# Two-layer FFN and mixer network followed by adaptively modulated blocks

A Trainium2 kernel in Tile, and a series of changes to it. Each change is traced through the code, then its result is given.

The kernel keeps the token rows in `xs` and runs `block1`: for each of two layers an `ffn1`, a `mixer1` and a second `ffn1`, all unrolled in Python. `load_w` brings an fp32 weight tile in by DMA and splits it into `hi` and `lo` float32r parts on the Scalar and Vector engines, and the Tensor engine sums the products of the parts in PSUM. The pools `wraw`, `whi` and `wlo` have three slots each, and the PSUM pools `fa` and `fb` hold the gate, up and down sums of `ffn1`. Beside this work, `tick` advances a generator of `ada` steps, which prepares `modc` and `rows` for the modulated blocks that follow. Tile orders readers and writers of each tile, and `after` adds an explicit order where two accumulation groups share a bank.

## The inputs

The reference program's inputs, by name, type and shape:

~~~text
x: float32 [1, 256, 1024]
positions: int32 [1, 256]
ffn1_norm: float32 [2, 1024]
ffn1_gate: float32 [2, 1024, 2816]
ffn1_up: float32 [2, 1024, 2816]
ffn1_down: float32 [2, 2816, 1024]
mix_norm: float32 [2, 1024]
w_in: float32 [2, 1024, 2304]
pool_w: float32 [2, 4, 64, 64]
pool_scale: float32 [2, 256]
conv_w: float32 [2, 31, 256]
conv_b: float32 [2, 256]
conv_ln_g: float32 [2, 256]
conv_ln_b: float32 [2, 256]
w_out: float32 [2, 1024, 1024]
ffn2_norm: float32 [2, 1024]
ffn2_gate: float32 [2, 1024, 2816]
ffn2_up: float32 [2, 1024, 2816]
ffn2_down: float32 [2, 2816, 1024]
final_norm: float32 [1024]
c_2: float32 [1, 1024]
ctx_2: float32 [1, 256, 1024]
c_ctx_2: float32 [1024]
w_ada_2: float32 [2, 1024, 6144]
b_ada_2: float32 [2, 6144]
norm_g_2: float32 [2, 4, 1024]
w_in_ab_2: float32 [1, 1024, 2560]
a_w_s_2: float32 [1, 4, 128, 128]
a_b_s_2: float32 [1, 4, 128]
a_v_g_2: float32 [1, 512]
b_rpb_2: float32 [1, 8, 15, 31]
w_out_ab_2: float32 [1, 1024, 1024]
w_qkv_c_2: float32 [1, 1024, 1536]
c_q_g_2: float32 [1, 64]
c_k_g_2: float32 [1, 64]
w_out_c_2: float32 [1, 1024, 1024]
w_up_2: float32 [2, 1024, 5632]
conv_w_2: float32 [2, 3, 5632]
conv_b_2: float32 [2, 5632]
w_down_2: float32 [2, 2816, 1024]
~~~

## The kernel

This version passes the check below. Parts that the changes do not touch are left out, as marked.

~~~python
import math
from contextlib import ExitStack
import numpy as np
import concourse.bass as bass
import concourse.tile as tile
from concourse import mybir
F32 = mybir.dt.float32
F32R = mybir.dt.float32r
I32 = mybir.dt.int32
AF = mybir.ActivationFunctionType
ALU = mybir.AluOpType
AX = mybir.AxisListType
PSUM = bass.MemoryType.PSUM
NOSYNC = mybir.DependencyInfo(mybir.DependencyClass.NoSync, mybir.DependencyReason.DATA)
D, DFF, S = 1024, 2816, 256
KD, KF = D // 128, DFF // 128
NEG = -1e30
NPOOL, PRB = 8, 3
NMM, NSP, NPY = 2, 3, 1
NHOLD = 2
HK, KM = 1, 1
KN = 20
EM = 6
RA, RB = 0.27, 2.4
SCALE = 0.125
RSQRT = (0.27405939, -4.24202642, 5.26542766, -0.903489949, 1.70681203)
TWO_PI = 2.0 * math.pi
def _const_tables():
    col = {}
    parts = []
    def put(name, arr):
        arr = np.asarray(arr, np.float32).reshape(128, -1)
        o = sum(p.shape[1] for p in parts)
        col[name] = (o, o + arr.shape[1])
        parts.append(arr)
    put("ident", np.eye(128))
# ... lines 37 to 55 left out
def _rpb_index():
    q, k = np.arange(256)[:, None], np.arange(256)[None, :]
    r, qc, kr, kc = q // 64, q % 64, k // 64, k % 64
    c0 = np.clip(qc - 8, 0, 48)
    inside = (kc >= c0) & (kc < c0 + 16)
    idx = (kr - r + 7) * 31 + (kc - qc + 15)
    return np.where(inside, idx, 15 * 31)
def _cols(v):
    v = np.asarray(v)
    return np.ascontiguousarray(v.reshape(-1, 128).T)
def _fm(w, n0, n1):
    w = np.asarray(w)[:, n0:n1]
    return w.reshape(-1, 128, (n1 - n0) // 256, 256).transpose(2, 1, 0, 3)
def _tm(w, n0, n1, width=512):
    w = np.asarray(w)[:, n0:n1]
    return w.reshape(-1, 128, (n1 - n0) // width, width).transpose(2, 1, 0, 3)
_QKV = ((256, 768), (1024, 1536), (768, 1024), (1536, 1792))
# ... lines 73 to 94 left out
    def put(name, arr):
        o = sum(p.shape[1] for p in parts)
        col[name] = (o, o + arr.shape[1])
        parts.append(arr)
# ... lines 99 to 109 left out
_PLAIN = ["final_norm", "w_ada_2", "b_ada_2", "norm_g_2", "a_b_s_2", "c_q_g_2", "c_k_g_2"]
def build(tc, a, out, col, ccol, stop=99):
    nc = tc.nc
    V, A, P, T = nc.vector, nc.scalar, nc.gpsimd, nc.tensor
    with ExitStack() as ctx:
        _build(ctx, tc, nc, V, A, P, T, a, out, col, ccol, stop)
def _build(ctx, tc, nc, V, A, P, T, a, out, col, ccol, stop):
    def pool(name, bufs, space=None, stack=None, side=None):
        kw = dict(space=space) if space is not None else {}
        if side is not None:
            kw["side"] = side
        return (stack or ctx).enter_context(tc.tile_pool(name=name, bufs=bufs, reuse_waits="tile", **kw))
    const = pool("const", 1)
    wraw = pool("wraw", 3)
    whi = pool("whi", 3)
    wlo = pool("wlo", 3)
    res = pool("res", 1)
    small = pool("small", 3)
    small.tile([128, 24], F32, name="pad", bufs=1)
    pool("padr", 1, side="right").tile([128, 24], F32, name="padr")
    pn = pool("pn", 2)
    tp = pool("tp", 2, PSUM)
    xs = res.tile([128, 2, D], F32, name="xs")
    xc = res.tile([128, 2, D], F32, name="xc")
    cst = const.tile([128, a["consts"].shape[1]], F32, name="cst")
    par = const.tile([128, a["params"].shape[1]], F32, name="par")
    nc.sync.dma_start(cst[:, :128], a["consts"][:, :128])
    for h in range(2):
        for tt in range(2):
            nc.sync.dma_start(xs[:, tt, h * 512:(h + 1) * 512],
                              a["x"][tt * 128:(tt + 1) * 128, h * 512:(h + 1) * 512])
    nc.sync.dma_start(par[:, :16], a["params"][:, :16])
    junk = res.tile([128, 512], F32, name="junk")
    xx = res.tile([128, KD, 2, 512], F32R, name="xT")
    xT = [xx[:, :, i] for i in range(2)]
    def C(name):
        lo, hi = ccol[name]
        return cst[:, lo:hi]
    def pcol(name, i):
        lo, _ = col[name]
        return par[:, lo + i:lo + i + 1]
    ident = C("ident")
    last_lo = []
    last_rsqrt = []
    hold = []
    def load_w(src, split=2):
        srcs = src if isinstance(src, list) else [src]
        k, n = sum(x.shape[1] for x in srcs), srcs[0].shape[2]
        raw = wraw.tile([128, 2048], F32, name="raw")[:, :k * n].rearrange("p (k n) -> p k n", n=n)
        k0 = 0
        for x in srcs:
            nc.sync.dma_start(raw[:, k0:k0 + x.shape[1]], x)
            k0 += x.shape[1]
        hi = whi.tile([128, 2048], F32R, name="hi")[:, :k * n].rearrange("p (k n) -> p k n", n=n)
        lo = wlo.tile([128, 2048], F32R, name="lo")[:, :k * n].rearrange("p (k n) -> p k n", n=n)
        step = -(-k // split)
        behind = hold.pop(0) if hold else ()
        for k0 in range(0, k, step):
            s = slice(k0, min(k, k0 + step))
            f = A.activation(hi[:, s], raw[:, s], AF.Copy)
            e = V.tensor_tensor(lo[:, s], raw[:, s], hi[:, s].bitcast(F32), op=ALU.subtract)
            for x, y in zip((f, e), behind):
                after(x, y)
        last_lo[:] = [e]
        return hi, lo
    def mm3(ps, l, r, li, ri, start, stop):
        lh, ll = l[0][li], l[1][li]
        rh, rl = r[0][ri], r[1][ri]
        f = T.matmul(ps, lh, rh, start=start, stop=False, skip_group_check=True)
        T.matmul(ps, lh, rl, start=False, stop=False, skip_group_check=True)
        e = T.matmul(ps, ll, rh, start=False, stop=stop, skip_group_check=True)
        return f, e
    def after(first, last):
        tc.add_manual_dep(first.ins, last.ins.name, NOSYNC, reason="groups of one bank in turn")
    def split(hi, lo, src, scale=None):
        return (A.activation(hi, src, AF.Copy),
                V.tensor_tensor(lo, src, hi.bitcast(F32), op=ALU.subtract))
    def rsqrt(v, n, root=1.0):
        y, t, u, w = (small.tile([128, n], F32, name=f"rs{i}", tag=f"rs{i}_{n}") for i in range(4))
# ... lines 189 to 200 left out
    def rstd(ssum, n, count, eps):
        v = small.tile([128, n], F32, name="rv", tag=f"rv{n}")
        V.tensor_scalar(v, ssum, count * eps, None, op0=ALU.add)
        return rsqrt(v, n, math.sqrt(count))
    def sumsq(tts):
        ss = small.tile([128, 4, 2], F32, name="ss")
        for tt in tts:
            for h in range(2):
                A.activation(junk, xs[:, tt, h * 512:(h + 1) * 512], AF.Square,
                             accum_out=ss[:, tt, h:h + 1])
        return ss
    def rms_cols(ss, t0, nt):
        v = small.tile([128, nt], F32, name="ssv", tag=f"ssv{nt}")
        V.scalar_tensor_tensor(v, ss[:, t0:t0 + nt, 0], D * 1e-6, ss[:, t0:t0 + nt, 1],
                               op0=ALU.add, op1=ALU.add)
        return rsqrt(v, nt, math.sqrt(D))
    class Norm1:
        def __init__(self, gname, l):
            self.gain, self.l = gname, l
            self.ss, self.done = None, 0
        def half(self):
            h, self.done = self.done, self.done + 1
            if h == 0:
                self.ss = small.tile([128, 2, 2], F32, name="ssp")
# ... lines 225 to 227 left out
            for k in range(4 * h, 4 * h + 4, 2):
                ps = tp.tile([128, 2, 256], F32, name="xtp", tag="tp")
# ... lines 230 to 239 left out
        def finish(self):
            while self.done < 2:
                self.half()
            r = rms_cols(self.ss, 0, 2)
            pr = tp.tile([128, 256], F32, name="prb", tag="tp")
            for tt in range(2):
                T.matmul(pr[:, tt * 128:(tt + 1) * 128], r[:, tt:tt + 1].to_broadcast([128, 128]), ident,
                         start=True, stop=True)
            rb = pn.tile([128, 256], F32, name="rb", tag="dg")
            A.activation(rb, pr, AF.Copy)
            return r, rb
    def fm_pair(mm, w, mcols, n, name):
        ps = mm.tile([128, 2, n], F32, name=name, tag="mm")
        last = None
        for j in range(2):
            for k in range(KD):
                f, e = mm3(ps[:, j], w, xT, (slice(None), k, slice(j * 128, (j + 1) * 128)),
                           (slice(None), k, slice(0, n)), k == 0, k == KD - 1)
                if k == 0 and last is not None:
                    after(f, last)
            last = e
        return ps
    def fm_both(mm, w, name):
        ps = mm.tile([128, 2, 2, 256], F32, name=name, tag="mm")
        for j in range(2):
            js = slice(j * 128, (j + 1) * 128)
            for k in range(KD):
                T.matmul(ps[:, j], w[0][:, k, js], xx[:, k, :, 0:256], start=k == 0, stop=False,
                         skip_group_check=True)
                T.matmul(ps[:, j, 0], w[1][:, k, js], xx[:, k, 0, 0:256], start=False, stop=k == KD - 1,
                         skip_group_check=True)
        return ps
    def ffn1(norm, nxt, wg, wu, wd, l, after_mixer, nside=0, early=None, between=None):
        with ExitStack() as st:
            work = pool("fwork", 2, stack=st, side="right")
            hp = pool("fh", 1, stack=st, side="right")
            banks = [pool(n, b, PSUM, st) for n, b in (("fa", 1), ("fb", 2))]
            turn = iter((banks[:1] if after_mixer else []) + (banks[1:] * 2 + banks[:1]) * 8)
            side_steps(6)
            r, rb = norm.finish()
            rh = small.tile([128, 2], F32, name="rh")
            V.tensor_scalar(rh, r, 0.5, None, op0=ALU.mult)
            hT = [hp.tile([128, KF, 256], F32R, name=n) for n in ("hTh", "hTl")]
            for m in range(0, KF, 2):
                cg = load_w(wg[m // 2])
                cu = load_w(wu[m // 2])
                if early is not None and m in (0, EM):
                    next(early)
                pg = fm_both(next(turn), cg, "pg")
                pu = fm_both(next(turn), cu, "pu")
                g = work.tile([128, 2, 256], F32, name="g")
                A.activation(g, pg[:, :, 1], AF.Copy)
                V.tensor_tensor(g, pg[:, :, 0], g, op=ALU.add)
                V.tensor_tensor(g, g, rb[:, None, :].to_broadcast([128, 2, 256]), op=ALU.mult)
                A.activation(g, g, AF.Silu)
                h = work.tile([128, 2, 256], F32, name="h")
                A.activation(h, pu[:, :, 1], AF.Copy)
                V.tensor_tensor(h, pu[:, :, 0], h, op=ALU.add)
                V.tensor_tensor(h, h, g, op=ALU.mult)
                split(hT[0][:, m:m + 2], hT[1][:, m:m + 2], h)
                tick(nside)
            if between is not None:
                between()
            for half in range(2):
                bank = banks[half == (nxt is None)]
                py = bank.tile([128, 2, 512], F32, name="py", tag="mm")
                py = [py[:, tt] for tt in range(2)]
                for k0 in range(0, KF, 4):
                    k1 = min(KF, k0 + 4)
                    if nxt and half and k0 == KN:
                        nxt.half()
                    cd = load_w(wd[half][:, k0:k1])
                    ks = [(k, tt) for k in range(k0, k1) for tt in range(2)]
                    if half and k1 == KF:
                        ks.sort(key=lambda x: x[1])
                    for k, tt in ks:
                            mm3(py[tt], hT, cd, (slice(None), k, slice(tt * 128, tt * 128 + 128)),
                                (slice(None), k - k0), k == 0, k == KF - 1)
                    tick(nside)
                for tt in range(2):
                    xv = xs[:, tt, half * 512:(half + 1) * 512]
                    V.scalar_tensor_tensor(xv, py[tt], rh[:, tt:tt + 1], xv, op0=ALU.mult, op1=ALU.add)
    def rope_tables():
        with ExitStack() as st:
            w = pool("rwork", 1, stack=st)
            pi = w.tile([128, 2], I32, name="pi")
            nc.sync.dma_start(pi, a["pos"])
            pf = w.tile([128, 2], F32, name="pf")
            V.tensor_copy(pf, pi)
            ang = w.tile([128, 2, 8], F32, name="ang")
            for tt in range(2):
                V.tensor_scalar(ang[:, tt], C("inv"), pf[:, tt:tt + 1], None, op0=ALU.mult)
            kk = w.tile([128, 2, 8], F32, name="kk")
# ... lines 333 to 348 left out
    def bc_mid(ap, n):
        return ap[:, None, :].to_broadcast([128, n, ap.shape[-1]])
    def mixer1(norm, nxt, l):
        w_fm, w_tm, w_out = a["w_in_fm"][l], a["w_in_tm"][l], a["w_out"][l]
        with ExitStack() as st:
# ... lines 354 to 364 left out
            ga = pn.tile([128, 2, 256], F32, name="ga", tag="xv", bufs=3)
            V.tensor_tensor(ga, pa, rb2, op=ALU.mult)
            gg = pn.tile([128, 2, 256], F32, name="gg", tag="xv", bufs=3)
            V.tensor_tensor(gg, pg, rb2, op=ALU.mult)
            A.activation(gg, gg, AF.Tanh, scale=0.5)
            hc = keep.tile([128, 2, 30 + 256], F32, name="hc")
            P.memset(hc[:, :, 0:30], 0.0)
            V.scalar_tensor_tensor(hc[:, :, 30:], gg, 1.0, ga, op0=ALU.add, op1=ALU.mult)
            qkv = keep.tile([128, 2, 1536], F32, name="qkv")
            def qkv_part(n):
                cw = [load_w(w_tm[n][:, k0:k0 + 4]) for k0 in (0, 4)]
                pq = [mm.tile([128, 512], F32, name="pq", tag="mm") for _ in range(2)]
                for k in range(KD):
                    for tt in range(2):
                        mm3(pq[tt], xT, cw[k // 4], (slice(None), k, slice(tt * 128, tt * 128 + 128)),
                            (slice(None), k % 4), k == 0, k == KD - 1)
                for tt in range(2):
                    A.activation(qkv[:, tt, n * 512:(n + 1) * 512], pq[tt], AF.Copy,
                                 scale=r[:, tt:tt + 1])
            def scores(qo, mask, name):
                v8 = qkv[:, :, qo:qo + 512].rearrange("p t (h d) -> p t h d", d=64)
                t1, t2 = v8[:, :, :, 0:8], v8[:, :, :, 8:16]
                cb, sb = (t[:, :, None, :].to_broadcast([128, 2, 8, 8]) for t in (cs, sn))
                rt = [work.tile([128, 2, 8, 8], F32, name=f"rt{i}", bufs=1) for i in range(4)]
                P.tensor_tensor(rt[0], t1, cb, op=ALU.mult)
                P.tensor_tensor(rt[1], t2, sb, op=ALU.mult)
                P.tensor_tensor(rt[2], t2, cb, op=ALU.mult)
                P.tensor_tensor(rt[3], t1, sb, op=ALU.mult)
                P.tensor_tensor(t1, rt[0], rt[1], op=ALU.subtract)
                P.tensor_tensor(t2, rt[2], rt[3], op=ALU.add)
                qkT = keep.tile([128, 4, 256], F32, name="qkT")
                for tt in range(2):
                    ps = tp.tile([128, 4, 128], F32, name="pqk", tag="tp")
                    for b in range(4):
                        T.transpose(ps[:, b], qkv[:, tt, qo + b * 128:qo + (b + 1) * 128], ident)
                    A.activation(qkT[:, :, tt * 128:(tt + 1) * 128], ps, AF.Copy)
                e0 = work.tile([128, 4, 128], F32, name="e0", bufs=1)
                e1 = work.tile([128, 4, 256], F32, name="e1", bufs=1)
                mx = small.tile([128, 8], F32, name="mx")
                den = small.tile([128, 8], F32, name="den")
                for qt in range(2):
                    nk = 128 + 128 * qt
                    pss = [ta.tile([128, 2, nk], F32, name="ps", tag="ta") for _ in range(2)]
                    for i in range(2):
                        for par in range(2):
                            hs = slice(64 * par, 64 * par + 64)
                            T.matmul(pss[par][:, i], qkT[hs, i, qt * 128:qt * 128 + 128], qkT[hs, 2 + i, 0:nk],
                                     start=True, stop=True)
                    mk = mask[:, 0:128] if qt == 0 else mask[:, 128:384]
                    for par in range(2):
                        e = (e0, e1)[qt][:, 2 * par:2 * par + 2]
                        c0 = 4 * qt + 2 * par
                        mc = slice(c0, c0 + 2)
                        V.scalar_tensor_tensor(e, pss[par], SCALE, bc_mid(mk, 2), op0=ALU.mult, op1=ALU.add)
                        V.reduce_max(mx[:, mc], e, axis=AX.X, negate=True)
                        for i in range(2):
                            A.activation(e[:, i], e[:, i], AF.Exp, bias=mx[:, c0 + i:c0 + i + 1],
                                         accum_out=den[:, c0 + i:c0 + i + 1])
                        V.reciprocal(den[:, mc], den[:, mc])
                        V.tensor_tensor(e, e, den[:, mc, None].to_broadcast([128, 2, nk]), op=ALU.mult)
                pt0 = keep.tile([128, 4, 256], F32, name=f"pt0{name}")
                pt1 = keep.tile([128, 4, 128], F32, name=f"pt1{name}")
                for src, ko, dst in ((e0, 0, pt0[:, :, 0:128]), (e1, 0, pt0[:, :, 128:256]), (e1, 128, pt1)):
                    ps = tp.tile([128, 4, 128], F32, name="ppt", tag="tp")
                    for h in range(4):
                        T.transpose(ps[:, h], src[:, h, ko:ko + 128], ident)
                    A.activation(dst, ps, AF.Copy)
                return pt0, pt1
            def values(pt, vo, m0):
                pt0, pt1 = pt
                for j in range(2):
                    ps = ta.tile([128, 256], F32, name="pyv", tag="ta")
# ... lines 437 to 442 left out
            def pool_mix(pp):
                up = keep.tile([128, 2, 16 + 256], F32, name="up")
                P.memset(up[:, :, 0:16], 0.0)
                V.tensor_tensor(up[:, :, 16:], pp, rb2, op=ALU.mult)
                s2 = work.tile([128, 2, 272], F32, name="s2", bufs=1)
                P.tensor_tensor(s2[:, :, 1:], up[:, :, 1:], up[:, :, :-1], op=ALU.add)
                s4 = work.tile([128, 2, 272], F32, name="s4", bufs=1)
                P.tensor_tensor(s4[:, :, 3:], s2[:, :, 3:], s2[:, :, 1:-2], op=ALU.add)
                s8 = work.tile([128, 272], F32, name="s8", bufs=1)
                P.tensor_tensor(s8[:, 7:], s4[:, 1, 7:], s4[:, 1, 3:-4], op=ALU.add)
                s16 = work.tile([128, 272], F32, name="s16", bufs=1)
                P.tensor_tensor(s16[:, 15:], s8[:, 15:], s8[:, 7:-8], op=ALU.add)
                sums = ((s2[0:64, 0], s4[64:128, 0]), (s8[0:64], s16[64:128]))
                pl = keep.tile([128, 2, 256], F32, name="pl")
                rw, rc = C("pool_rw"), C("pool_rc").rearrange("p (j t) -> p j t", j=2)
                for j in range(2):
                    for s in range(2):
                        hs = slice(64 * s, 64 * s + 64)
                        sv = sums[j][s]
                        e = work.tile([128, 16], F32, name="pe16")
                        P.tensor_tensor(e[hs], sv[:, 16:32], rc[hs, j], op=ALU.mult)
                        P.tensor_tensor(pl[hs, j, 0:16], e[hs], up[hs, j, 16:32], op=ALU.subtract)
                        V.scalar_tensor_tensor(pl[hs, j, 16:], sv[:, 32:], rw[hs, j:j + 1], up[hs, j, 32:],
                                               op0=ALU.mult, op1=ALU.subtract)
                for j in range(2):
                    ps = tp.tile([128, 256], F32, name="pps", tag="tp")
                    for s in range(2):
                        hs = slice(64 * s, 64 * s + 64)
                        T.matmul(ps[hs], poolw[hs, l, j, :], pl[hs, j, :], start=True, stop=True)
                    sc = pcol("pool_scale", l * 2 + j)
                    A.activation(mixT[0][:, j], ps, AF.Copy, scale=sc)
                    V.scalar_tensor_tensor(mixT[1][:, j], ps, sc, mixT[0][:, j].bitcast(F32),
                                           op0=ALU.mult, op1=ALU.subtract)
            def conv_module():
                yc = keep.tile([128, 2, 256], F32, name="yc")
                yp = keep.tile([128, 256], F32, name="yp")
                for t in range(NPOOL):
                    pr = work.tile([128, 256], F32, name="pr", bufs=PRB)
# ... lines 481 to 495 left out
                pm = ta.tile([128, 256], F32, name="pm", tag="ta")
# ... lines 497 to 500 left out
                sq = work.tile([128, 2, 272], F32, name="sq", tag="s2", bufs=1)[:, :, :256]
                A.activation(sq, yc, AF.Square)
                pv = tp.tile([128, 2], F32, name="pv", tag="tp")
# ... lines 504 to 508 left out
                prl = tp.tile([128, 256], F32, name="prl", tag="tp")
                for tt in range(2):
                    T.matmul(prl[:, tt * 128:(tt + 1) * 128], rl[:, tt:tt + 1].to_broadcast([128, 128]),
                             ident, start=True, stop=True)
                for j in range(2):
                    V.tensor_tensor(yc[:, j], yc[:, j], prl, op=ALU.mult)
                    A.activation(yc[:, j], yc[:, j], AF.Identity, scale=pcol("conv_ln_g", l * 2 + j),
                                 bias=pcol("conv_ln_b", l * 2 + j))
                th = work.tile([128, 2, 272], F32, name="th", tag="s4", bufs=1)[:, :, :256]
                A.activation(th, yc, AF.Tanh, scale=0.5)
                V.scalar_tensor_tensor(yc, th, 1.0, yc, op0=ALU.add, op1=ALU.mult)
                A.activation(mixT[0][:, 6:8], yc, AF.Copy, scale=0.5)
                V.scalar_tensor_tensor(mixT[1][:, 6:8], yc, 0.5, mixT[0][:, 6:8].bitcast(F32),
                                       op0=ALU.mult, op1=ALU.subtract)
            qkv_part(0)
            pp = fm_pair(mm, load_w(w_fm[2]), 0, 256, "pp")
            pt_moba = scores(0, C("causal"), "m")
            qkv_part(1)
            pool_mix(pp)
            qkv_part(2)
            pt_dil = scores(512, C("dil"), "d")
            conv_module()
            values(pt_moba, 1024, 2)
            values(pt_dil, 1280, 4)
            po = [[mm.tile([128, 512], F32, name="po", tag="mm") for _ in range(2)] for _ in range(2)]
            for k0 in range(0, KD, 2):
                cw = load_w(w_out[k0 // 2])
                def part(k, half):
                    for tt in range(2):
                        mm3(po[tt][half], mixT, cw, (slice(None), k, slice(tt * 128, tt * 128 + 128)),
                            (slice(None), k - k0, slice(half * 512, half * 512 + 512)), k == 0, k == KD - 1)
                ks = (k0, k0 + 1)
                for k, half in ([(k, h) for k in ks for h in range(2)] if k0 < KD - 2 else
                                [(k, h) for h in range(2) for k in ks]):
                    part(k, half)
                    if k == KD - 1:
# ... lines 545 to 547 left out
                        if half == 0:
                            nxt.half()
    def row_bc(src, n=128):
        return src.rearrange("(o d) -> o d", o=1).to_broadcast([n, src.shape[0]])
    scr = ctx.enter_context(tc.tile_pool(name="scr", bufs=1, space=bass.MemoryType.DRAM))
    sc_c = const.tile([128, 2, KD], F32, name="sc_c")
    ones = const.tile([128, 1], F32, name="ones")
    P.memset(ones, 1.0)
    mean = const.tile([128, 1], F32, name="mean")
    P.memset(mean, 1.0 / 256)
    poolw = const.tile([128, 2, 2, 64], F32, name="poolw")
    cs = const.tile([128, 2, 8], F32, name="cs")
    sn = const.tile([128, 2, 8], F32, name="sn")
    def setup():
        nc.sync.dma_start(par[:, 16:], a["params"][:, 16:])
        for s, n in enumerate(("c_2", "c_ctx_2")):
            lo, hi = col[n]
            A.activation(sc_c[:, s], par[:, lo:hi], AF.Silu)
        yield
        nc.sync.dma_start(cst[:, 128:], a["consts"][:, 128:])
        nc.sync.dma_start(poolw, a["pool_w"])
        nc.sync.dma_start(xc, a["ctx_2"].rearrange("(t p) d -> p t d", p=128))
        rope_tables()
        yield
    mods = [(const.tile([128, 6, KD, 2], F32, name=f"modc{l}"),
             scr.tile([2, 2, 2, 512], F32, name=f"rows{l}")) for l in range(2)]
    aacc = [res.tile([128, 1024], F32, name=f"aacc{s}") for s in range(2)]
    def ada(l, v):
        modc, rows = mods[l]
        ns = 2 if l == 0 or v < 2 else 1
        for k in range(KD):
            if k % 2 == 0:
                raw = wraw.tile([128, 2048], F32, name="raw").rearrange("p (k n) -> p k n", k=2)
# ... lines 581 to 593 left out
        ps = tp.tile([128, 512], F32, name="par_", tag="tp")[:nr]
# ... lines 595 to 599 left out
        br = pn.tile([128, 512], F32, name="abr", tag="xv", bufs=3)[:nr]
# ... lines 601 to 604 left out
        if v % 3 < 2:
            pt = tp.tile([128, 4, 128], F32, name="padt", tag="tp")[:, :, :nr]
# ... lines 607 to 611 left out
        else:
            i = v // 3
            gp = pn.tile([128, 512], F32, name="agp", tag="xv", bufs=3)[:nr]
# ... lines 615 to 621 left out
    def ada_steps(l):
        for v in range(6):
            yield from ada(l, v)
    side = [ada_steps(l) for l in range(2)]
    owed, left = [0.0], [0]
    def side_steps(n):
        owed[0], left[0] = 0.0, n
    def tick(n, l=0):
        owed[0] += n
        while owed[0] >= 1 and left[0] > 0:
            owed[0] -= 1
            left[0] -= 1
            next(side[l], None)
    def block1():
        norms = [Norm1(g, l) for l in range(2) for g in ("ffn1_norm", "mix_norm", "ffn2_norm")] + [None]
        for l in range(2):
            n = norms[3 * l:]
            ffn1(n[0], n[1], a["ffn1_gate"][l], a["ffn1_up"][l], a["ffn1_down"][l], l, False, RA, (setup(), None)[l])
            mixer1(n[1], n[2], l)
            ffn1(n[2], n[3], a["ffn2_gate"][l], a["ffn2_up"][l], a["ffn2_down"][l], l, True, RA,
                 between=(None, even_ctx)[l])
    def final_norm1():
        ss = sumsq((0, 1))
        r = rms_cols(ss, 0, 2)
        for h in range(2):
            hs = slice(512 * h, 512 * h + 512)
            gB = pn.tile([128, 512], F32, name="gB", tag="xv", bufs=3)
            nc.sync.dma_start(gB, row_bc(a["final_norm"][hs]))
            for tt in range(2):
                V.scalar_tensor_tensor(xs[:, tt, hs], xs[:, tt, hs], r[:, tt:tt + 1], gB,
                                       op0=ALU.mult, op1=ALU.mult)
    def X(tt):
        return xs[:, tt] if tt < 2 else xc[:, tt - 2]
    def modulation(l, i, ns):
        modc = mods[l][0]
        t = pn.tile([128, KD, 2], F32, name="acol")
# ... lines 658 to 662 left out
    def squares(tt, dst):
        for h in range(2):
            A.activation(junk, X(tt)[:, h * 512:(h + 1) * 512], AF.Square, accum_out=dst[:, h:h + 1])
    def stats2(s):
        ss = small.tile([128, 2, 2], F32, name="ssp")
        for t in range(2):
            squares(2 * s + t, ss[:, t])
        r = rms_cols(ss, 0, 2)
        dg = pn.tile([128, 2, 128], F32, name="dg")
        for t in range(2):
            V.tensor_scalar(dg[:, t], ident, r[:, t:t + 1], None, op0=ALU.mult)
        return dg
    def prenorm2(s, mod, src=None, dg=None):
# ... lines 676 to 678 left out
        for k in range(0, KD, 2):
            ps = tp.tile([128, 2, 256], F32, name="xtp", tag="tp")
            v = pn.tile([128, 2, 256], F32, name="xv", bufs=3)
# ... lines 682 to 693 left out
    def gate_rows(rows, i, ns):
        for s in range(ns):
            nc.sync.dma_start(aacc[s], row_bc(rows[i, s].rearrange("h n -> (h n)")))
        return aacc
    def post_evict(src, tt, c0, gB, ysb, ss, i):
        n = src.shape[-1]
        A.activation(junk[:, :n], src, AF.Square, accum_out=ss[:, tt, i:i + 1])
        def gated():
            V.tensor_tensor(ysb[:, tt, c0:c0 + n], src, gB[:, c0:c0 + n], op=ALU.mult)
# ... lines 703 to 706 left out
    def post_apply(tt, ysb, ss, gated, dst=None):
        if gated:
            v = small.tile([128, 1], F32, name="ssv", tag="ssv1")
# ... lines 710 to 720 left out
    def tm_tiles(mms, lhs, w, tts, name, cut=False):
        cw = [load_w(w[:, k0:k0 + 4]) for k0 in (0, 4)]
        for i, tt in enumerate(tts):
            n = 256 if cut and tt == tts[-1] else 512
            for c0 in range(0, 512, n):
                ps = mms[min(i, len(mms) - 1)].tile([128, 512], F32, name=name, tag="mm")[:, :n]
# ... lines 727 to 730 left out
    def fm_wide(mm, w, j, name, streams=(0, 1)):
        ps = mm.tile([128, 512], F32, name=name, tag="mm")
# ... lines 733 to 738 left out
    def mm3_pair(ps, l, r, lf, rf):
        halves = [slice(64 * s, 64 * s + 64) for s in range(2)]
        for li, ri in ((0, 0), (0, 1), (1, 0)):
            for s, hs in enumerate(halves):
                T.matmul(ps[s], l[li][(hs,) + lf], r[ri][(hs,) + rf], start=(li, ri) == (0, 0),
                         stop=li == 1, skip_group_check=True)
    def transpose_to(dst, e, nb):
        ps = tp.tile([128, nb, 128], F32, name="ppt", tag="tp")
        for b in range(nb):
            T.transpose(ps[:, b], e[:, b * 128:(b + 1) * 128], ident)
        A.activation(dst, ps, AF.Copy)
    def pv_pair(py, v, pt, cols, nkt, last):
        ends = []
        for kt in range(nkt):
# ... lines 753 to 775 left out
            def norm():
                parts = prenorm2(s, mod, ysb[:, 2 * s:2 * s + 2])
                if ysb.shape[1] == 2:
                    hold[:] = [()] + [parts[HK]] * NHOLD
            return norm
    def out_norm(l, ns, w_out, lhs, mms, keep, mod):
        rows = mods[l][1]
        ysb = keep.tile([128, 2 * ns, D], F32, name="ysb")
        ss = small.tile([128, 4, 3], F32, name="ss3")
        sq = [small.tile([128, 2, 2], F32, name="ssp") for _ in range(2)]
# ... lines 786 to 800 left out
    def even_ctx():
        carry.append(modulation(0, 0, 2))
        prenorm2(1, carry[0], dg=stats2(1))
    def mixer_even(l, mod, mod_next):
# ... lines 805 to 807 left out
        with ExitStack() as st:
# ... lines 809 to 811 left out
            qT = [keep.tile([128, 4, 512], F32R, name=n) for n in ("qTh", "qTl")]
            kT = [keep.tile([128, 4, 512], F32R, name=n) for n in ("kTh", "kTl")]
            vb = keep.tile([128, 4, 512], F32, name="vb")
            vn = gm.tile([128, 4, 512], F32, name="vn")
            u = [t[:, h * 512:h * 512 + 512] for t in aacc for h in range(2)]
            st6 = small.tile([128, 4, 6], F32, name="st6")
            mv = small.tile([128, 4, 2], F32, name="mv")
            def gmlp():
                wst = pn.tile([128, 4, 128], F32, name="wst", tag="xv", bufs=3)
                nc.sync.dma_start(wst, a["a_w_s_t"])
                bsB = pn.tile([128, 4, 128], F32, name="bsB", tag="xv", bufs=3)
                nc.sync.dma_start(bsB.rearrange("p g i -> p (g i)"),
                                  row_bc(a["a_b_s_2"][l // 2].rearrange("g i -> (g i)")))
                for g in range(4):
                    ps = tp.tile([128, 4, 128], F32, name="psg", tag="tp")
                    for tt in tts:
                        T.matmul(ps[:, tt], vn[:, tt, g * 128:(g + 1) * 128], wst[:, g], start=True, stop=True)
                    ya = pn.tile([128, 4, 128], F32, name="ya", tag="xv", bufs=3)
# ... lines 830 to 833 left out
            with ExitStack() as st2:
# ... lines 835 to 839 left out
                def va(tt):
                    ps = mm.tile([128, 512], F32, name="pva", tag="mm")
# ... lines 842 to 847 left out
                def u_part(c, w, streams):
                    cs_ = slice(256 * streams[0], 256 * streams[-1] + 256)
                    for j in range(2):
                        ps = fm_wide(mm, w, j, "pfm", streams)
                        A.activation(u[2 * c + j][:, cs_], ps[:, cs_], AF.Gelu_apprx_tanh)
# ... lines 853 to 873 left out
            with ExitStack() as st2:
# ... lines 875 to 877 left out
                def biases(i):
                    rp = []
                    for s in range(2):
                        rp.append(pn.tile([128, 2, 256], F32, name="rp", tag="xv", bufs=3))
                        nc.sync.dma_start(rp[s], a["rpb"][2 * i + s])
                    return rp
                def weights(i, qt, rp):
                    ps = [sp.tile([128, 512], F32, name="psx", tag="s") for _ in range(2)]
                    mm3_pair(ps, qT, kT, (i, slice(qt * 128, qt * 128 + 128)), (i,))
                    mx = small.tile([128, 2], F32, name="mx2", bufs=4)
                    den = small.tile([128, 2], F32, name="den2", bufs=4)
                    es = [work.tile([128, 512], F32, name="ex") for _ in range(2)]
                    pt = [work.tile([128, 4, 128], F32, name="ptx") for _ in range(2)]
# ... lines 891 to 900 left out
                for i in range(4):
# ... lines 902 to 910 left out
                    py = pyp.tile([128, 2, 256], F32, name="pyb")
# ... lines 912 to 916 left out
                    ps = [sp.tile([128, 2, 256], F32, name="psc", tag="s") for _ in range(2)]
# ... lines 918 to 921 left out
                    for s in range(2):
                        mx = small.tile([128, 2], F32, name="mx2", bufs=4)
                        den = small.tile([128, 2], F32, name="den2", bufs=4)
                        V.reduce_max(mx, ps[s], axis=AX.X, negate=True)
                        V.tensor_scalar(mx, mx, SCALE, None, op0=ALU.mult)
                        e = work.tile([128, 512], F32, name="ex")
# ... lines 928 to 934 left out
                        pt.append(work.tile([128, 4, 128], F32, name="ptx"))
# ... lines 936 to 950 left out
    def conv_ffn(l, ns, mod_next, dst=None):
# ... lines 952 to 954 left out
        with ExitStack() as st:
# ... lines 956 to 958 left out
            ysb = xc if ns == 1 else keep.tile([128, 2 * ns, D], F32, name="ysb")
            ss = small.tile([128, 4, 3], F32, name="ss3")
            sq = [small.tile([128, 2, 2], F32, name="ssp") for _ in range(2)] if dst is None else None
            gmax = max(g1 - g0 for g0, g1 in groups)
            hT = [keep.tile([128, gmax, n], F32R, name=nm) for nm in ("chh", "chl")]
            tts = tuple(range(2 * ns))
            side_steps(24)
            def act(pa, pg, ms, hi, lo, nseg):
                shape = [128, len(pa), 256 * nseg]
                ta = work.tile([128, 512], F32, name="ta")[:, :shape[1] * shape[2]]
                tg = work.tile([128, 512], F32, name="tg")[:, :shape[1] * shape[2]]
# ... lines 970 to 976 left out
            def down(half, g0, g1, tail):
                cols = [[(0, 256), (256, 512)] if tail and t == tts[-1] else [(0, 512)] for t in tts]
                ps = [[mm.tile([128, 512], F32, name="pyd", tag="mm")[:, :c1 - c0] for c0, c1 in cols[t]] for t in tts]
                def one(t, k, cw, kb, i=None):
                    for j, (c0, c1) in enumerate(cols[t]):
                        if i in (None, j):
                            mm3(ps[t][j], hT, cw, (slice(None), k, slice(t * 128, t * 128 + 128)),
                                (slice(None), k - kb, slice(c0, c1)), k == 0, k == g1 - g0 - 1)
# ... lines 985 to 1000 left out
            def down_last(g0, g1):
                cw = [load_w([w_down[h][:, k:k + 2] for h in range(2)]) for k in range(g0, g1, 2)]
                for t in tts:
                    ps = [mm.tile([128, 512], F32, name="pyd", tag="mm") for _ in range(2)]
# ... lines 1005 to 1049 left out
                def finish(tt, gated):
                    f = tile_after(tt, ysb, ss, gated, mod, sq, dst)
                    if f:
                        later.append(f)
# ... lines 1054 to 1067 left out
    def mixer_odd(l, mod_next):
        w_qkv, w_out = a["w_qkv"], a["w_out_c"]
        mixT = [t[:, :, 256:] for t in xT]
        with ExitStack() as st:
            keep = pool("okeep", 1, stack=st)
            qT = keep.tile([128, 16, 256], F32R, name="qTo")
            kT = [keep.tile([128, 4, 512], F32R, name=n) for n in ("kToh", "kTol")]
            kr = xc[:, 0].rearrange("p (t n) -> p t n", t=4)
            vv = xc[:, 1].rearrange("p (t n) -> p t n", t=4)
            st1 = ExitStack()
            mm = pool("omm", 6, PSUM, st1)
            st2 = ExitStack()
            work = pool("owork", 1, stack=st2, side="right")
            gq = work.tile([128, 2, 64], F32, name="gq")
            nc.sync.dma_start(gq[:, 0], row_bc(a["c_q_g_2"][l // 2]))
            nc.sync.dma_start(gq[:, 1], row_bc(a["c_k_g_2"][l // 2]))
            axc, axs = (C(n).rearrange("p (t d) -> p t d", t=2) for n in ("axc", "axs"))
            tab = work.tile([128, 2, 2, 4, 32], F32, name="tab")
            for w in range(2):
                for tt in range(2):
                    for i, (src, o) in enumerate(((axc, 0), (axs, 32), (axs, 0), (axc, 32))):
                        P.tensor_tensor(tab[:, w, tt, i], src[:, tt], gq[:, w, o:o + 32], op=ALU.mult)
            ssk = small.tile([128, 4, 4], F32, name="ssk")
            ssx = [small.tile([128, 2, 8], F32, name=f"ssx{c}", bufs=1) for c in range(2)]
            rq = []
            def head_sumsq(src, dst, nh):
                sq = work.tile([128, 512], F32, name="sq", tag="eo", bufs=4).rearrange("p (h d) -> p h d", d=64)[:, :nh]
                A.activation(sq.rearrange("p h d -> p (h d)"), src, AF.Square)
                V.reduce_sum(dst, sq, axis=AX.X)
            def rope(src, tb, nh):
                t = [work.tile([128, 8, 32], F32, name=f"rp{i}")[:, :nh] for i in range(4)]
                for i, o in enumerate((0, 32, 0, 32)):
                    V.tensor_tensor(t[i], src[:, :, o:o + 32], bc_mid(tb[:, i], nh), op=ALU.mult)
                return t
            pending = []
            def behind(f, *args):
                pending.append((f, args))
            def flush():
                for f, args in pending:
                    f(*args)
                pending.clear()
            def transpose_q(qs, dst):
                ps = tp.tile([128, 4, 128], F32, name="pqt", tag="tp")
                for b in range(4):
                    T.transpose(ps[:, b], qs[:, b].bitcast(F32), ident)
                A.activation(dst, ps, AF.Copy)
            def transpose_k(kd, tt):
                ps = tp.tile([128, 4, 128], F32, name="pkt", tag="tp")
                for g in range(4):
                    T.transpose(ps[:, g], kd[:, g].rearrange("p s d -> p (s d)"), ident)
                split(*(t[:, :, tt * 128:(tt + 1) * 128] for t in kT), ps)
            def q_part(c):
                for tt, pq in tm_tiles([mm], xT, w_qkv[c], (0, 1), "pq"):
                    flush()
                    head_sumsq(pq, ssx[c][:, tt], 8)
                    t = rope(pq.rearrange("p (h d) -> p h d", d=64), tab[:, 0, tt], 8)
                    qr = pn.tile([128, 512], F32, name="qr", tag="xv", bufs=3)
                    q3 = qr.rearrange("p (h d) -> p h d", d=64)
                    for i, (o, op) in enumerate(((0, ALU.subtract), (32, ALU.add))):
                        P.tensor_tensor(q3[:, :, o:o + 32], t[2 * i], t[2 * i + 1], op=op)
                    for h0 in (0, 4):
                        qs = pn.tile([128, 4, 128], F32R, name="qs", tag="xv", bufs=3)
                        split(qs[:, :, :64], qs[:, :, 64:], q3[:, h0:h0 + 4])
                        behind(transpose_q, qs, qT[:, 8 * c + h0:8 * c + h0 + 4, tt * 128:(tt + 1) * 128])
                r = rstd(ssx[c].rearrange("p t h -> p (t h)"), 16, 64, 1e-6)
                rs = small.tile([128, 16], F32, name=f"rq{c}", bufs=1)
                V.tensor_scalar(rs, r, SCALE, None, op0=ALU.mult)
                rq.append(rs.rearrange("p (t h) -> p t h", t=2))
            q_part(0)
            for tt, pk in tm_tiles([mm], xT, w_qkv[2], (0, 1, 2, 3), "pkv"):
                flush()
                head_sumsq(pk[:, :256], ssk[:, tt], 4)
                A.activation(kr[:, tt], pk[:, :256], AF.Copy)
                A.activation(vv[:, tt], pk[:, 256:], AF.Copy)
                rk = rstd(ssk[:, tt], 4, 64, 1e-6)
                k3 = kr[:, tt].rearrange("p (h d) -> p h d", d=64)
                kd = pn.tile([128, 4, 2, 64], F32, name="kd", tag="xv", bufs=3)
                k4 = k3[:, :, None, :].to_broadcast([128, 4, 2, 64])
                if tt < 2:
                    t = rope(k3, tab[:, 1, tt], 4)
                    V.tensor_tensor(k3[:, :, 0:32], t[0], t[1], op=ALU.subtract)
                    V.tensor_tensor(k3[:, :, 32:64], t[2], t[3], op=ALU.add)
                else:
# ... lines 1151 to 1158 left out
            def attend(i):
                py = pyp.tile([128, 256], F32, name="pyo")
# ... lines 1161 to 1163 left out
                for qt in range(2):
                    qs = slice(qt * 128, qt * 128 + 128)
                    ps = [sp.tile([128, 512], F32, name="pso") for _ in range(2)]
# ... lines 1167 to 1171 left out
                    mx = small.tile([128, 2], F32, name="mx2", bufs=4)
                    den = small.tile([128, 2], F32, name="den2", bufs=4)
                    sc = rq[i // 4][:, qt, 2 * (i % 4):2 * (i % 4) + 2]
                    es = [work.tile([128, 512], F32, name="eo", bufs=4) for _ in range(2)]
                    pt = [work.tile([128, 4, 128], F32, name="pto", bufs=4) for _ in range(2)]
# ... lines 1177 to 1205 left out
def kernel(**inputs):
# ... lines 1207 to 1210 left out
    aps = {n: nc.dram_tensor(f"in_{n}", v.shape, mybir.dt.from_np(v.dtype), kind="ExternalInput").ap()
           for n, v in arrays.items()}
    out = nc.dram_tensor("out_0", (S, D), F32, kind="ExternalOutput").ap()
# ... lines 1214 to 1218 left out
~~~

## The check

Each version is built for the chip and then run in the instruction-level simulator with its race detector on. The run must end, and the outputs must be finite and agree with the reference within bounds. A version can fail by a data race (a PSUM bank conflict among them), a semaphore race, a deadlock, NaN or inf, wrong values, a read of memory that it has not written, or a refusal by the build. The simulator fills memory that was never written with NaN and refuses most reads of bytes that still belong to an earlier tile. Tile gives a tile its slot at its first write; tiles of one tag take their slots in the order in which the code first writes them, while other ready work may be reordered; a deadlock over slots is found when the kernel is built.

## Change 1, to the kernel above

~~~diff
--- before.py
+++ after.py
@@ -134,11 +134,18 @@
     cst = const.tile([128, a["consts"].shape[1]], F32, name="cst")
     par = const.tile([128, a["params"].shape[1]], F32, name="par")
     nc.sync.dma_start(cst[:, :128], a["consts"][:, :128])
+    nc.sync.dma_start(par[:, :16], a["params"][:, :16])
+    first = [(a[n][0][0], wraw.tile([128, 2048], F32, name="raw").rearrange("p (k n) -> p k n", k=KD))
+             for n in ("ffn1_gate", "ffn1_up")]
     for h in range(2):
         for tt in range(2):
             nc.sync.dma_start(xs[:, tt, h * 512:(h + 1) * 512],
                               a["x"][tt * 128:(tt + 1) * 128, h * 512:(h + 1) * 512])
-    nc.sync.dma_start(par[:, :16], a["params"][:, :16])
+        src, raw = first[0]
+        nc.sync.dma_start(raw[:, 4 * h:4 * h + 4], src[:, 4 * h:4 * h + 4])
+    src, raw = first[1]
+    for h in range(2):
+        nc.sync.dma_start(raw[:, 4 * h:4 * h + 4], src[:, 4 * h:4 * h + 4])
     junk = res.tile([128, 512], F32, name="junk")
     xx = res.tile([128, KD, 2, 512], F32R, name="xT")
     xT = [xx[:, :, i] for i in range(2)]
@@ -155,11 +162,14 @@
     def load_w(src, split=2):
         srcs = src if isinstance(src, list) else [src]
         k, n = sum(x.shape[1] for x in srcs), srcs[0].shape[2]
-        raw = wraw.tile([128, 2048], F32, name="raw")[:, :k * n].rearrange("p (k n) -> p k n", n=n)
-        k0 = 0
-        for x in srcs:
-            nc.sync.dma_start(raw[:, k0:k0 + x.shape[1]], x)
-            k0 += x.shape[1]
+        if first:
+            raw = first.pop(0)[1]
+        else:
+            raw = wraw.tile([128, 2048], F32, name="raw")[:, :k * n].rearrange("p (k n) -> p k n", n=n)
+            k0 = 0
+            for x in srcs:
+                nc.sync.dma_start(raw[:, k0:k0 + x.shape[1]], x)
+                k0 += x.shape[1]
         hi = whi.tile([128, 2048], F32R, name="hi")[:, :k * n].rearrange("p (k n) -> p k n", n=n)
         lo = wlo.tile([128, 2048], F32R, name="lo")[:, :k * n].rearrange("p (k n) -> p k n", n=n)
         step = -(-k // split)
@@ -259,15 +269,16 @@
                     after(f, last)
             last = e
         return ps
-    def fm_both(mm, w, name):
+    def fm_both(mm, w, name, kstep=KD):
         ps = mm.tile([128, 2, 2, 256], F32, name=name, tag="mm")
-        for j in range(2):
-            js = slice(j * 128, (j + 1) * 128)
-            for k in range(KD):
-                T.matmul(ps[:, j], w[0][:, k, js], xx[:, k, :, 0:256], start=k == 0, stop=False,
-                         skip_group_check=True)
-                T.matmul(ps[:, j, 0], w[1][:, k, js], xx[:, k, 0, 0:256], start=False, stop=k == KD - 1,
-                         skip_group_check=True)
+        for k0 in range(0, KD, kstep):
+            for j in range(2):
+                js = slice(j * 128, (j + 1) * 128)
+                for k in range(k0, k0 + kstep):
+                    T.matmul(ps[:, j], w[0][:, k, js], xx[:, k, :, 0:256], start=k == 0, stop=False,
+                             skip_group_check=True)
+                    T.matmul(ps[:, j, 0], w[1][:, k, js], xx[:, k, 0, 0:256], start=False, stop=k == KD - 1,
+                             skip_group_check=True)
         return ps
     def ffn1(norm, nxt, wg, wu, wd, l, after_mixer, nside=0, early=None, between=None):
         with ExitStack() as st:
@@ -285,8 +296,9 @@
                 cu = load_w(wu[m // 2])
                 if early is not None and m in (0, EM):
                     next(early)
-                pg = fm_both(next(turn), cg, "pg")
-                pu = fm_both(next(turn), cu, "pu")
+                kstep = 4 if early is not None and m == 0 else KD
+                pg = fm_both(next(turn), cg, "pg", kstep)
+                pu = fm_both(next(turn), cu, "pu", kstep)
                 g = work.tile([128, 2, 256], F32, name="g")
                 A.activation(g, pg[:, :, 1], AF.Copy)
                 V.tensor_tensor(g, pg[:, :, 0], g, op=ALU.add)
@@ -521,9 +533,9 @@
                 V.scalar_tensor_tensor(mixT[1][:, 6:8], yc, 0.5, mixT[0][:, 6:8].bitcast(F32),
                                        op0=ALU.mult, op1=ALU.subtract)
             qkv_part(0)
+            qkv_part(1)
+            pt_moba = scores(0, C("causal"), "m")
             pp = fm_pair(mm, load_w(w_fm[2]), 0, 256, "pp")
-            pt_moba = scores(0, C("causal"), "m")
-            qkv_part(1)
             pool_mix(pp)
             qkv_part(2)
             pt_dil = scores(512, C("dil"), "d")
@@ -638,7 +650,7 @@
             n = norms[3 * l:]
             ffn1(n[0], n[1], a["ffn1_gate"][l], a["ffn1_up"][l], a["ffn1_down"][l], l, False, RA, (setup(), None)[l])
             mixer1(n[1], n[2], l)
-            ffn1(n[2], n[3], a["ffn2_gate"][l], a["ffn2_up"][l], a["ffn2_down"][l], l, True, RA,
+            ffn1(n[2], n[3], a["ffn2_gate"][l], a["ffn2_up"][l], a["ffn2_down"][l], l, True, (RA, 0.0)[l],
                  between=(None, even_ctx)[l])
     def final_norm1():
         ss = sumsq((0, 1))
~~~

The change preloads the first two weight tiles, splits the first `fm_both` calls by `kstep`, reorders `mixer1`, and passes a rate of 0.0 to the last `ffn1`. Two things are to be checked: whether the two `j` groups that `kstep` interleaves lie in separate PSUM banks, and whether `side[0]` still takes every `ada` step before `modc` and `rows` of layer 0 are read.

`ps` is `[128, 2, 2, 256]` in fp32, so each `ps[:, j]` is 512 values, one whole 2 KiB bank. The page "PSUM — Partial Sum Buffer" of the Trainium skill confines what a group's first matmul clears to its own bank. Interleaving the two `j` groups by four `k` is harmless.

`ada_steps(0)` runs six `ada(0, v)`, each taking four `raw` tiles (`k % 2 == 0` over `KD` = 8). One tile per step makes 24 steps, the four times `side_steps(6)` of the kernel. A call ticks 23 times, and 23 × 0.27 = 6.21 gives six steps, so three calls give 18. In the last call `(RA, 0.0)[l]` is 0.0, `owed[0]` stays 0.0, and `next(side[l], None)` never runs.

Eighteen steps finish v = 0 to 3 and stop inside v = 4. Since 4 % 3 < 2, that v fills an entry of layer 0's `modc`, which the modulation for i = 1 then reads unwritten. The gate row of v = 5 is missing too; `post_evict` applies a gate downstream of the modulated input.

Verdict: it reads memory that it has not written, or goes out of bounds.

Result: the version read memory that it had not written, or went out of bounds.

~~~text
RuntimeError: Attempt to read data for sbuf tensor modc0_112 (id: 20) accessed memory that's uninitialized
~~~

## Change 2, to the kernel above

~~~diff
--- before.py
+++ after.py
@@ -134,11 +134,18 @@
     cst = const.tile([128, a["consts"].shape[1]], F32, name="cst")
     par = const.tile([128, a["params"].shape[1]], F32, name="par")
     nc.sync.dma_start(cst[:, :128], a["consts"][:, :128])
+    nc.sync.dma_start(par[:, :16], a["params"][:, :16])
+    first = [(a[n][0][0], wraw.tile([128, 2048], F32, name="raw").rearrange("p (k n) -> p k n", k=KD))
+             for n in ("ffn1_gate", "ffn1_up")]
     for h in range(2):
         for tt in range(2):
             nc.sync.dma_start(xs[:, tt, h * 512:(h + 1) * 512],
                               a["x"][tt * 128:(tt + 1) * 128, h * 512:(h + 1) * 512])
-    nc.sync.dma_start(par[:, :16], a["params"][:, :16])
+        src, raw = first[0]
+        nc.sync.dma_start(raw[:, 4 * h:4 * h + 4], src[:, 4 * h:4 * h + 4])
+    src, raw = first[1]
+    for h in range(2):
+        nc.sync.dma_start(raw[:, 4 * h:4 * h + 4], src[:, 4 * h:4 * h + 4])
     junk = res.tile([128, 512], F32, name="junk")
     xx = res.tile([128, KD, 2, 512], F32R, name="xT")
     xT = [xx[:, :, i] for i in range(2)]
@@ -155,11 +162,14 @@
     def load_w(src, split=2):
         srcs = src if isinstance(src, list) else [src]
         k, n = sum(x.shape[1] for x in srcs), srcs[0].shape[2]
-        raw = wraw.tile([128, 2048], F32, name="raw")[:, :k * n].rearrange("p (k n) -> p k n", n=n)
-        k0 = 0
-        for x in srcs:
-            nc.sync.dma_start(raw[:, k0:k0 + x.shape[1]], x)
-            k0 += x.shape[1]
+        if first:
+            raw = first.pop(0)[1]
+        else:
+            raw = wraw.tile([128, 2048], F32, name="raw")[:, :k * n].rearrange("p (k n) -> p k n", n=n)
+            k0 = 0
+            for x in srcs:
+                nc.sync.dma_start(raw[:, k0:k0 + x.shape[1]], x)
+                k0 += x.shape[1]
         hi = whi.tile([128, 2048], F32R, name="hi")[:, :k * n].rearrange("p (k n) -> p k n", n=n)
         lo = wlo.tile([128, 2048], F32R, name="lo")[:, :k * n].rearrange("p (k n) -> p k n", n=n)
         step = -(-k // split)
@@ -259,15 +269,16 @@
                     after(f, last)
             last = e
         return ps
-    def fm_both(mm, w, name):
+    def fm_both(mm, w, name, kstep=KD):
         ps = mm.tile([128, 2, 2, 256], F32, name=name, tag="mm")
-        for j in range(2):
-            js = slice(j * 128, (j + 1) * 128)
-            for k in range(KD):
-                T.matmul(ps[:, j], w[0][:, k, js], xx[:, k, :, 0:256], start=k == 0, stop=False,
-                         skip_group_check=True)
-                T.matmul(ps[:, j, 0], w[1][:, k, js], xx[:, k, 0, 0:256], start=False, stop=k == KD - 1,
-                         skip_group_check=True)
+        for k0 in range(0, KD, kstep):
+            for j in range(2):
+                js = slice(j * 128, (j + 1) * 128)
+                for k in range(k0, k0 + kstep):
+                    T.matmul(ps[:, j], w[0][:, k, js], xx[:, k, :, 0:256], start=k == 0, stop=False,
+                             skip_group_check=True)
+                    T.matmul(ps[:, j, 0], w[1][:, k, js], xx[:, k, 0, 0:256], start=False, stop=k == KD - 1,
+                             skip_group_check=True)
         return ps
     def ffn1(norm, nxt, wg, wu, wd, l, after_mixer, nside=0, early=None, between=None):
         with ExitStack() as st:
@@ -285,8 +296,9 @@
                 cu = load_w(wu[m // 2])
                 if early is not None and m in (0, EM):
                     next(early)
-                pg = fm_both(next(turn), cg, "pg")
-                pu = fm_both(next(turn), cu, "pu")
+                kstep = 4 if early is not None and m == 0 else KD
+                pg = fm_both(next(turn), cg, "pg", kstep)
+                pu = fm_both(next(turn), cu, "pu", kstep)
                 g = work.tile([128, 2, 256], F32, name="g")
                 A.activation(g, pg[:, :, 1], AF.Copy)
                 V.tensor_tensor(g, pg[:, :, 0], g, op=ALU.add)
~~~

The change issues the first gate and up weight loads among and right after the `xs` loads, hands them to `load_w` through `first`, and splits the first `fm_both` calls by `kstep`. Two things are to be checked: whether the first two `load_w` calls ask for exactly the weights held in `first`, and whether each `start=True` matmul clears no bits of the other `j` group's open sum.

`first` holds `a["ffn1_gate"][0][0]`, then `a["ffn1_up"][0][0]`. `block1` opens with `ffn1` on `a["ffn1_gate"][0]` and `a["ffn1_up"][0]`, whose m = 0 pass calls `load_w(wg[0])` and `load_w(wu[0])` before `next(early)`. `first.pop(0)` returns the tiles in that order, and the third call finds the list empty and loads for itself. The slices `4 * h:4 * h + 4` for h = 0, 1 write all eight `k` of each tile, and 8 × 256 is the shape `load_w` expects. The pair occupies two of the three `wraw` slots, and Tile orders the split after the DMAs.

`ps[:, j]` spans 2 × 256 fp32 values, 2 KiB, so j = 0 and j = 1 have a bank each. With `kstep` = 4 the order is j = 0 then j = 1 over k 0–3, and again over k 4–7. By the Trainium skill's page "PSUM — Partial Sum Buffer", a first matmul clears the bits of its own bank only. `start=k == 0` comes once per `j`, so j = 1's start leaves the half-finished sum of j = 0 accumulating.

Verdict: it passes the check.

Result: the version passed the check.

## Change 3, on top of change 2

~~~diff
--- before.py
+++ after.py
@@ -296,26 +296,20 @@
                 cu = load_w(wu[m // 2])
                 if early is not None and m in (0, EM):
                     next(early)
-                kstep = 4 if early is not None and m == 0 else KD
-                pg = fm_both(next(turn), cg, "pg", kstep)
-                pu = fm_both(next(turn), cu, "pu", kstep)
+                pg = fm_pair(next(turn), cg, m, 256, "pg")
+                pu = fm_pair(next(turn), cu, m, 256, "pu")
                 g = work.tile([128, 2, 256], F32, name="g")
-                A.activation(g, pg[:, :, 1], AF.Copy)
-                V.tensor_tensor(g, pg[:, :, 0], g, op=ALU.add)
-                V.tensor_tensor(g, g, rb[:, None, :].to_broadcast([128, 2, 256]), op=ALU.mult)
+                V.tensor_tensor(g, pg, rb[:, None, :].to_broadcast([128, 2, 256]), op=ALU.mult)
                 A.activation(g, g, AF.Silu)
                 h = work.tile([128, 2, 256], F32, name="h")
-                A.activation(h, pu[:, :, 1], AF.Copy)
-                V.tensor_tensor(h, pu[:, :, 0], h, op=ALU.add)
-                V.tensor_tensor(h, h, g, op=ALU.mult)
+                V.tensor_tensor(h, pu, g, op=ALU.mult)
                 split(hT[0][:, m:m + 2], hT[1][:, m:m + 2], h)
                 tick(nside)
             if between is not None:
                 between()
             for half in range(2):
                 bank = banks[half == (nxt is None)]
-                py = bank.tile([128, 2, 512], F32, name="py", tag="mm")
-                py = [py[:, tt] for tt in range(2)]
+                py = [bank.tile([128, 512], F32, name="py", tag="mm") for _ in range(2)]
                 for k0 in range(0, KF, 4):
                     k1 = min(KF, k0 + 4)
                     if nxt and half and k0 == KN:
~~~

The change computes gate and up in `ffn1` with `fm_pair` instead of `fm_both`, and allocates `py` as two one-bank tiles instead of one two-bank tile. Two things are to be checked: whether the two groups that `fm_pair` puts in one bank run strictly in turn, and whether the pools `fa` and `fb` have slots for both `py` tiles while their sums are open together.

`fm_pair` gives the two `j` groups one bank of 2 × 256 fp32 values. `after(f, last)` puts the first matmul of j = 1 behind the last of j = 0, so its `start=True` meets a finished sum. The bank is shared in turn.

`fa` has one slot of tag "mm" and `fb` two. In the first `ffn1`, `nxt` is set, so `banks[half == (nxt is None)]` is `fb` for half 0, where two `py` tiles fit, and `fa` for half 1. There `py[0]` takes the only slot at k = 0. It gives it back after its `V.scalar_tensor_tensor`, which needs the sum through k = 21.

`py[1]` is first written at k = 0 as well, so its matmuls wait for that slot. The weights of k0 = 0, 4 and 8 fill the three slots of `whi`, and each is still owed to matmuls of `py[1]`. The weights of k0 = 12 therefore get no `hi`. `py[0]` cannot go past k = 11, never finishes, and never frees `fa`. Each waits for the other. Behind them, raw tiles for k0 = 12, 16 and 20 fill `wraw`, which also blocks the `ada` load of the last tick.

Verdict: it deadlocks.

Result: the version deadlocked.

~~~text
DeadlockException: Deadlock detected!
Tile py_1775 (needed by I-1787, InstMatmult from kernel.py::188) is waiting for a slot of tag 'mm' of pool 'fa' (bufs=1); all of that tag's slots are held by py_1774.
Tile hi_1880 (needed by I-1882, InstActivation from kernel.py::179) is waiting for a slot of tag 'hi' (without tag= or offset=, a tile's tag is its name) of pool 'whi' (bufs=3); all of that tag's slots are held by hi_1778, hi_1810, hi_1848.
Tile raw_1983 (needed by I-1984, InstDMACopy from kernel.py::587) is waiting for a slot of tag 'raw' (without tag= or offset=, a tile's tag is its name) of pool 'wraw' (bufs=3); all of that tag's slots are held by raw_1878, raw_1910, raw_1963.
If the tiles on a line above must be live at the same time, raise bufs= for their tag or give some of them another tag.
[cut]
~~~
